# A change to a kernel

A Trainium2 kernel in raw Bass for eight cores. Each change is traced through the code before it is run; then its result is given, and at the end why.

## The inputs

From the reference program:

~~~python
D_MODEL = 1024
BATCH = 4
SEQ = 8192
DEPTH = 1
HEAD_DIM = 64
HEADS_PER_GROUP = 4
DILATED_PATTERNS = ((128, 1), (512, 4), (2048, 16))
N_GROUPS_A = 3
N_HEADS_A = N_GROUPS_A * HEADS_PER_GROUP
ATTN_WIDTH = N_HEADS_A * HEAD_DIM
ATTN_OUT_WIDTH = HEADS_PER_GROUP * HEAD_DIM
ALIBI_SPAN = 8.0
MASK_VALUE = -1e30
CONV_WIDTH = 768
CONV_K = 3
N_BRANCHES = 2
IN_COLS = 3 * ATTN_WIDTH + 3 * CONV_WIDTH + N_BRANCHES * D_MODEL
N_EXPERT_GROUPS = 4
EXPERTS_PER_GROUP = 8
N_EXPERTS = N_EXPERT_GROUPS * EXPERTS_PER_GROUP
TOP_K_WITHIN = 2
EXPERT_FF = 512
RMS_EPS = 1e-6
kernel_name = "hybrid_dilated_attn_shortconv_hmoe_encoder"
def setup_inputs(seed: int = 0) -> dict:
    key = jax.random.key(seed)
    ks = jax.random.split(key, 20)
    f32 = jnp.float32
    D = D_MODEL
    def nrm(k, shape, fan_in):
        return jax.random.normal(k, shape, f32) * (fan_in ** -0.5)
    return {
        "x": jax.random.normal(ks[0], (BATCH, SEQ, D), f32),
        "norm_mix_g": 1.0 + 0.02 * jax.random.normal(ks[1], (DEPTH, D), f32),
        "w_in": nrm(ks[2], (DEPTH, D, IN_COLS), D),
        "b_gate": 0.01 * jax.random.normal(ks[3], (DEPTH, N_BRANCHES * D), f32),
        "conv_w": nrm(ks[4], (DEPTH, CONV_K, CONV_WIDTH), CONV_K),
        "w_attn_out": nrm(ks[5], (DEPTH, ATTN_OUT_WIDTH, D), ATTN_OUT_WIDTH),
        "w_conv_out": nrm(ks[6], (DEPTH, CONV_WIDTH, D), CONV_WIDTH),
        "w_out": nrm(ks[7], (DEPTH, D, D), D),
        "norm_ffn_g": 1.0 + 0.02 * jax.random.normal(ks[8], (DEPTH, D), f32),
        "w_route_group": nrm(ks[9], (DEPTH, D, N_EXPERT_GROUPS), D),
        "b_route_group": 0.01 * jax.random.normal(ks[10], (DEPTH, N_EXPERT_GROUPS), f32),
        "w_route_expert": nrm(ks[11], (DEPTH, D, N_EXPERTS), D),
        "b_route_expert": 0.01 * jax.random.normal(ks[12], (DEPTH, N_EXPERTS), f32),
        "w1": nrm(ks[13], (DEPTH, N_EXPERTS, D, EXPERT_FF), D),
        "w3": nrm(ks[14], (DEPTH, N_EXPERTS, D, EXPERT_FF), D),
        "w2": nrm(ks[15], (DEPTH, N_EXPERTS, EXPERT_FF, D), EXPERT_FF),
        "norm_final_g": 1.0 + 0.02 * jax.random.normal(ks[16], (D,), f32),
    }
~~~

## The kernel

This version passes the check below. Parts that the changes do not touch are left out, as marked.

~~~python
import numpy as np
from contextlib import ExitStack
import concourse.bass as bass
import concourse.mybir as mybir
from concourse.bass_utils import run_bass_kernel_spmd
F32 = mybir.dt.float32
BF16 = mybir.dt.bfloat16
I32 = mybir.dt.int32
AF = mybir.ActivationFunctionType
ALU = mybir.AluOpType
AX = mybir.AxisListType
D = 1024
U = 2048
HALO = 1024
EXT = U + 2 * HALO
NT_EXT = EXT // 128
NT_OWN = U // 128
DIL = (1, 4, 16)
# ... lines 19 to 34 left out
def sl_(start, step, n=128):
    return slice(start, start + (n - 1) * step + 1, step)
# ... lines 37 to 39 left out
class Late:
    def __init__(self, fn):
        self.fn = fn
# ... lines 43 to 48 left out
class Buf:
    __slots__ = ("name", "w", "r", "sem", "cnt", "bar")
    def __init__(self, name, bar=True):
        self.name = name
        self.bar = bar
        self.w = None
        self.r = {}
        self.sem = None
        self.cnt = 0
class Sched:
    CE = ("pe", "act", "dve", "pool")
    ALL = ("pe", "act", "dve", "pool", "sp")
    def __init__(self, nc, es):
        self.nc = nc
        self.es = es
        self.prog = {e: [] for e in self.ALL}
        self.esem = {e: es.enter_context(nc.semaphore("es_" + e)) for e in self.CE}
        self.ecnt = {e: 0 for e in self.CE}
        self.waited = {e: {} for e in self.ALL}
        self.nsem = 0
        self.ninstr = 0
        self.dma_bufs = []
        self.semcache = {}
        self.regs = {}
    def _wait(self, eng, ev):
        if ev is None:
            return
        sem, val = ev
        if eng == "pe" and sem is self.esem["pe"]:
            return
        key = id(sem)
        if self.waited[eng].get(key, 0) >= val:
            return
        self.waited[eng][key] = val
        self.prog[eng].append(("w", None, sem, val))
    def _deps(self, eng, reads, writes):
        for b in reads:
            self._wait(eng, b.w)
        for b in writes:
            self._wait(eng, b.w)
            for ev in list(b.r.values()):
                self._wait(eng, ev)
    def _commit(self, ev, reads, writes):
        sem, val = ev
        for b in reads:
            b.r[id(sem)] = ev
# ... lines 95 to 97 left out
    def op(self, eng, fns, reads=(), writes=()):
        self._deps(eng, reads, writes)
        if not isinstance(fns, (list, tuple)):
            fns = [fns]
        calls = [f(REC) for f in fns]
        for c in calls[:-1]:
            self.prog[eng].append(("i", c, None, 0))
        self.ecnt[eng] += 1
        sem = self.esem[eng]
        self.prog[eng].append(("i", calls[-1], sem, 1))
        ev = (sem, self.ecnt[eng])
        self._commit(ev, reads, writes)
        self.ninstr += len(fns)
        return ev
    def dma(self, q, fn, reads=(), writes=(), sembuf=None):
        self._deps(q, reads, writes)
        b = sembuf
        if b.sem is None:
            if b.name in self.semcache:
                old = self.semcache[b.name]
                b.sem, b.cnt = old.sem, old.cnt
                self.dma_bufs.remove(old)
            else:
                b.sem = self.es.enter_context(self.nc.semaphore("ds%d" % self.nsem))
# ... lines 122 to 125 left out
        self.prog[q].append(("i", fn(REC), b.sem, 16))
        ev = (b.sem, b.cnt)
        self._commit(ev, reads, writes)
        return ev
    def replay(self, eng, e):
        for kind, c, sem, inc in self.prog[eng]:
            if kind == "w":
                e.wait_ge(sem, inc)
            elif kind == "f":
                c(e)
            else:
# ... lines 137 to 151 left out
                if sem is not None:
                    ins.then_inc(sem, inc)
    def reg(self, e, key, ap, hi, mod=1):
# ... lines 155 to 158 left out
    def run(self, eng, fn, reads=()):
        self._deps(eng, reads, ())
        self.prog[eng].append(("f", fn, None, 0))
    def barrier(self, engs=None, skip=()):
        engs = engs or self.ALL
        for e in engs:
            for x in self.CE:
                if self.ecnt[x] > 0:
                    self._wait(e, (self.esem[x], self.ecnt[x]))
        for b in self.dma_bufs:
            if b.bar and b not in skip:
                for e in engs:
                    self._wait(e, (b.sem, b.cnt))
def build_nc(NU):
    nc = bass.Bass("TRN2", target_bir_lowering=False)
    es_outer = ExitStack()
    with es_outer as es:
        S = Sched(nc, es)
        def din(name, shape):
            return nc.dram_tensor(name, list(shape), F32, kind="ExternalInput").ap()
        x_d = din("x", [NU, EXT, D])
# ... lines 180 to 197 left out
        abias_d = din("abias", [128, 3 * 2 * 4 * 128])
# ... lines 199 to 204 left out
        def sb(name, shape, dt):
            return es.enter_context(nc.sbuf_tensor(name, list(shape), dt))
        ident_bf = sb("ident_bf", [128, 128], BF16)
        ones_bf = sb("ones_bf", [128, 64], BF16)
        g1col = sb("g1col", [128, 8], F32)
        g2col = sb("g2col", [128, 8], F32)
# ... lines 211 to 225 left out
        arena = sb("arena", [128, ARENA // 4], F32)
        def view(off, shape, dt):
            n = 1
            for s_ in shape[1:]:
                n *= s_
            esz = 2 if dt == BF16 else 4
            nb = n * esz
            assert off % 4 == 0 and nb % 4 == 0 and off + nb <= ARENA, (off, nb)
            ap = arena[:, off // 4:(off + nb) // 4]
            if dt != F32:
                ap = ap.bitcast(dt)
            if len(shape) == 3:
                ap = ap.rearrange("p (a b) -> p a b", a=shape[1])
            elif len(shape) == 4:
                ap = ap.rearrange("p (a b c) -> p a b c", a=shape[1], b=shape[2])
            return ap
        KB = 1024
        banks = [es.enter_context(nc.psum_tensor("bank%d" % i, [128, 512], F32)) for i in range(8)]
        pb = [Buf("bank%d" % i) for i in range(8)]
# ... lines 245 to 253 left out
        S.dma("pool", lambda e: e.dma_start(out=ident_bf[:, :], in_=ident_d[:, :]), writes=[b_ident], sembuf=b_ident)
        def load_consts():
            for q, b, dst, src in (
                    ("sp", b_const, g1col[:, :], g1_d[:, :]),
                    ("sp", b_const, g2col[:, :], g2_d[:, :]),
                    ("sp", b_const, bgate[:, :], bg_d[:, :]),
                    ("sp", b_const, cwcol[:, :, :], cw_d.rearrange("p (c k) -> p c k", k=3)),
                    ("sp", b_const, br_bc[:, 0:4], brg_d.partition_broadcast(128)),
                    ("sp", b_const, br_bc[:, 4:36], bre_d.partition_broadcast(128)),
                    ("sp", b_const, kbias[:, :], kb_d[:, :]),
                    ("sp", b_const, rc[:, :], rc_d[:, :]),
                    ("pool", b_constp, wr_bf[:, :, 0:4], wrg_d.rearrange("(c p) n -> p c n", p=128)),
                    ("pool", b_constp, wr_bf[:, :, 4:36], wre_d.rearrange("(c p) n -> p c n", p=128))):
                S.dma(q, lambda e, dst=dst, src=src: e.dma_start(out=dst, in_=src), sembuf=b)
            for b in (b_const, b_constp):
                b.w = (b.sem, b.cnt)
        S.op("dve", [lambda e: e.memset(ones_bf[:, :], 1.0), lambda e: e.memset(mhalf[:, :], -0.5)], writes=[b_ones])
        def norm_sq(src_ap, src_bufs, sq_ap, sq_buf, si):
            st = b_stat[si % 64]
            ca = stat_a[:, si % 64:si % 64 + 1]
            S.op("act", lambda e: e.activation(out=sq_ap, in_=src_ap, func=AF.Square, accum_out=ca),
                 reads=src_bufs, writes=[sq_buf, st])
        def norm_rstd(si):
            st = b_stat[si % 64]
            ca = stat_a[:, si % 64:si % 64 + 1]
            cb = stat_b[:, si % 64:si % 64 + 1]
            cc = stat_c[:, si % 64:si % 64 + 1]
            S.op("pool", lambda e: e.tensor_scalar(out=cb, in0=ca, scalar1=1.0 / D, scalar2=1e-6, op0=ALU.mult, op1=ALU.add),
                 reads=[], writes=[st])
            S.op("pool", lambda e: e.tensor_tensor(out=cc, in0=cb, in1=mhalf[:, 0:1], op=ALU.pow), reads=[b_ones], writes=[st])
            return cc, st
        def norm_fin(src_ap, src_bufs, gcol, dst_ap, dst_buf, xn_ap, xn_buf, si, pbank, on_dve=False):
            st = b_stat[si % 64]
            cc = stat_c[:, si % 64:si % 64 + 1]
            if on_dve:
                S.op("dve", lambda e: e.tensor_scalar(out=xn_ap, in0=src_ap, scalar1=cc, scalar2=None, op0=ALU.mult),
                     reads=src_bufs + [st], writes=[xn_buf])
            else:
                S.op("act", lambda e: e.activation(out=xn_ap, in_=src_ap, func=AF.Identity, scale=cc),
                     reads=src_bufs + [st], writes=[xn_buf])
            pt = bank_bf(pbank)
            S.op("pe", [lambda e, c=c: e.transpose(out=pt[:, c, :], in_=xn_ap[:, c * 128:(c + 1) * 128], identity=ident_bf[:, :])
                        for c in range(8)], reads=[xn_buf, b_ident], writes=[pb[pbank]])
            S.op("dve", lambda e: e.tensor_tensor(out=dst_ap, in0=pt[:, :, :], in1=gcol[:, :].unsqueeze(2).to_broadcast([128, 8, 128]), op=ALU.mult),
                 reads=[pb[pbank], b_const], writes=[dst_buf])
        b_wb = Buf("wb", bar=False)
        pc = [0]
        def precast(n):
            if pc[0] >= 3 * NE:
                return
            S._wait("pool", (S.esem["pe"], S.ecnt["pe"]))
            while n > 0 and pc[0] < 3 * NE:
# ... lines 306 to 308 left out
                js = slice(j * 4096, (j + 1) * 4096)
                S.dma("pool", lambda e, ex=ex, js=js: e.dma_start(out=wb_d[ex][:, js], in_=wexp_d[ex][:, js]), sembuf=b_wb)
# ... lines 311 to 340 stand in the diff
            def load_qkv(g):
# ... lines 342 to 372 stand in the diff
            pTs = [view(A3 + i * KB, [128, 512], BF16) for i in range(NSL)]
            Ssb = [view(A3 + 4 * KB + i * 2 * KB, [128, 512], F32) for i in range(NSL)]
            b_pT = [Buf("pT%d" % i) for i in range(NSL)]
# ... lines 376 to 381 stand in the diff
            pbi = 0
            evac_i = 0
            for g in range(3):
                dil = DIL[g]
# ... lines 386 to 392 stand in the diff
                    if evac_i % 2 == 0:
                        S.op("act", lambda e: e.copy(out=dst, in_=src), reads=reads, writes=writes)
                    else:
                        S.op("dve", lambda e: e.tensor_copy(out=dst, in_=src), reads=reads, writes=writes)
                for c in range(2):
# ... lines 398 to 404 stand in the diff
                        S.op("act", lambda e: e.copy(out=q_sb[0:64, c, 0, tb * 512:(tb + 1) * 512], in_=banks[bk][0:64, :]), reads=[pb[bk]], writes=[b_q])
                        S.op("dve", lambda e: e.tensor_copy(out=q_sb[64:128, c, 1, tb * 512:(tb + 1) * 512], in_=banks[bk][64:128, :]), reads=[pb[bk]], writes=[b_q])
                precast(1)
# ... lines 408 to 420 stand in the diff
                for i0 in range(0, len(vlist), 2):
                    if i0 == 8:
                        precast(1)
                    bk = pbi % 4
                    pbi += 1
                    pair = vlist[i0:i0 + 2]
# ... lines 427 to 436 stand in the diff
                    evac(v_sb[:, vl0:vl0 + n, :], banks[bk][:, 0:256 * n].rearrange("p (a b) -> p a b", a=n), [pb[bk]], [b_v])
                if g + 1 < 3:
                    load_qkv(g + 1)
# ... lines 440 to 443 left out
                def emit_S(i):
                    r, j, kk = steps[i]
                    kt = j + kk
                    bk = 2 + (i % NSL)
                    ks = HALO + r + dil * (128 * kt - 64) - kbase
                    qs = r + dil * 128 * j
                    fns = []
# ... lines 451 to 455 left out
                    sl = i % NSL
# ... lines 457 to 462 left out
                def emit_rest(i):
                    r, j, kk = steps[i]
                    kt = j + kk
                    sl = i % NSL
                    vl = vt_local(g, r, kt)
                    nb = 6 + ((i // 2) % 2)
                    fns = []
                    for hp in range(2):
                        for h in (hp, 2 + hp):
                            fns.append(lambda e, h=h, hp=hp, nb=nb: e.matmul(
                                banks[nb][64 * hp:64 * hp + 64, (h // 2) * 128:(h // 2 + 1) * 128], lhsT=v_sb[:, vl, h * 64:(h + 1) * 64],
                                rhs=pTs[sl][:, h * 128:(h + 1) * 128], start=(kk == 0 and h == hp), stop=(kk == 1),
                                skip_group_check=True, tile_position=(0, 64 * hp)))
# ... lines 476 to 491 left out
                emit_S(2)
                for i in range(len(steps)):
# ... lines 494 to 500 stand in the diff
            ybT = view(A1, [128, 6, U], BF16)
            b_attn, b_yb = Buf("attn_T"), Buf("ybT")
            def attn_norm(tb):
                blk = slice(tb * 512, (tb + 1) * 512)
# ... lines 505 to 509 left out
            UW = U + 2
            cg_sb = [view(o, [128, 512], F32) for o in (A1 + 44 * KB + 512, A3 + 22 * KB)]
            cge = view(A1 + 46 * KB + 512, [128, 4], F32)
            c1_sb = [view(A1 + 24 * KB + i * 2 * KB, [128, 512], F32) for i in range(2)]
            u_sb = [view(A1 + 28 * KB + i * 8256, [128, UW], F32) for i in range(2)]
            b_cg = [Buf("cg%d" % i) for i in range(2)]
# ... lines 516 to 530 stand in the diff
                      writes=[b_bun[sl][2]], sembuf=b_bun[sl][2])
                S.dma("pool", lambda e: e.dma_start(out=wg_b[sl].rearrange("p a c n -> p (a c n)"), in_=wgt_d[dcol]),
                      writes=[b_bun[sl][0]], sembuf=b_bun[sl][0])
            def conv_in(c, tb, it):
                wv_ = wcv[c % 2]
# ... lines 536 to 542 stand in the diff
                                                      start=(dc == 0), stop=(dc == 7)) for dc in range(8)]
# ... lines 544 to 553 stand in the diff
                S.op("pe", mm(bC, 0, own, 0, 512), reads=[bwv] + hb, writes=[pb[bC]])
                S.op("act", lambda e: e.copy(out=cg_sb[ss], in_=banks[bA][:, :]), reads=[pb[bA]], writes=[b_cg[ss]])
                S.op("dve", lambda e: e.tensor_tensor(out=uu[:, 1 + tb * 512:513 + tb * 512], in0=cg_sb[ss], in1=banks[bB][:, :], op=ALU.mult),
                     reads=[b_cg[ss], pb[bB]], writes=[b_u[c % 2]])
            def conv_out(c, tb, it):
                ss = it % 2
                c1 = c1_sb[ss]
                uu = u_sb[c % 2]
# ... lines 562 to 564 left out
                S.op("dve", lambda e: e.scalar_tensor_tensor(out=c1, in0=uu[:, o + 1:o + 513], scalar=cwcol[:, c, 1:2], in1=c1, op0=ALU.mult, op1=ALU.add),
                     reads=[b_u[c % 2]], writes=[b_c1[ss]])
                S.op("dve", lambda e: e.scalar_tensor_tensor(out=c1, in0=uu[:, o + 2:o + 514], scalar=cwcol[:, c, 2:3], in1=c1, op0=ALU.mult, op1=ALU.add),
# ... lines 568 to 576 stand in the diff
            load_wcv(1)
            S.dma("pool", lambda e: e.dma_start(out=wout_sb.rearrange("p c n -> p (c n)"), in_=wout_d), writes=[b_wout], sembuf=b_wout)
            its = [(c, tb) for c in range(6) for tb in range(4)]
            for it, (c, tb) in enumerate(its):
                if tb == 1 and 1 <= c < 5:
                    load_wcv(c + 1)
                if c == 5 and tb in (0, 2):
                    load_bundle(tb // 2)
                conv_in(c, tb, it)
                if it > 0:
# ... lines 587 to 620 stand in the diff
                    S.op("pe", [lambda e, c=c: e.matmul(banks[bYB][:, :], lhsT=wco_b[sl][:, c, :], rhs=ybT[:, c, blk],
                                                        start=(c == 0), stop=(c == 5)) for c in range(6)],
# ... lines 623 to 632 stand in the diff
                    S.op("act", lambda e: e.activation(out=g1s, in_=banks[bG1][:, :], func=AF.Sigmoid, bias=bgate[:, 8 + dcol:9 + dcol]),
                         reads=[pb[bG1], b_const], writes=[b_gt[gs + 1]])
                    S.op("dve", lambda e: e.tensor_tensor(out=g0s, in0=g0s, in1=banks[bYA][:, :], op=ALU.mult),
# ... lines 636 to 673 stand in the diff
                norm_sq(acc[ot], [b_xin[ot]], sq4, b_sq4, ot)
                norm_rstd(ot)
            for ot in range(NT_OWN):
                if ot + 3 < NT_OWN:
                    p4_wout(ot + 3)
                if ot + 2 < NT_OWN:
                    norm_sq(acc[(ot + 2) % NXI], [b_xin[(ot + 2) % NXI]], sq4, b_sq4, ot + 2)
                    norm_rstd(ot + 2)
                p4_rest(ot)
                if ot >= 1:
# ... lines 684 to 693 stand in the diff
        w1v = view(KEEP, [128, T], F32)
        w2v = view(KEEP + 128, [128, T], F32)
# ... lines 696 to 699 left out
        off = [0, 0]
        def rv(shape, dt=F32):
# ... lines 702 to 705 left out
            if off[0] + nb > off[1]:
                off[0], off[1] = regions.pop(0)
            assert off[0] + nb <= off[1], (off, nb)
# ... lines 709 to 717 stand in the diff
        c4 = rc[:, 288:292]
        c8 = rc[:, 292:300]
# ... lines 720 to 763 left out
        cmp6 = rv([128, 5])
# ... lines 765 to 774 stand in the diff
        ring8 = arena[:, :].bitcast(mybir.dt.uint8)
        ring_at = lambda r, o, n: ring8[:, bass.ds(r + 2 * o, 2 * n)].bitcast(BF16)
        regs = {}
        def ring_load(j):
# ... lines 779 to 782 left out
            S.dma("sp", lambda e: e.dma_start(out=Late(lambda: ring_at(regs["ld"][1], 0, WROW)),
                                              in_=Late(lambda: wb_d[bass.ds(regs["ld"][0], 1)].rearrange("a p n -> p (a n)")),
                                              cond=Late(lambda: regs["ld"][2])),
                  reads=[b_wb], writes=[b_ring[j % RING]], sembuf=b_ring[j % RING])
        def gather(j):
            S.dma("pool", lambda e: e.indirect_dma_start(out=xg[j % NXG], out_offset=None, in_=xn_d,
                                                         in_offset=bass.IndirectOffsetOnAxis(ap=tok_i[:, j:j + 1], axis=0),
                                                         bounds_check=Late(lambda: NTOK - 1), oob_is_err=False),
                  reads=[b_tok], writes=[b_xg[j % NXG]], sembuf=b_xg[j % NXG])
        S.op("pool", [lambda e, i=i: e.memset(xg[i], 0.0) for i in range(NXG)], writes=b_xg)
        coarse = logits[:, :, 0:4]
        fine = logits[:, :, 4:36].rearrange("p t (g e) -> p t g e", g=4)
        LG = [b_log]
        def bc(ap, n):
# ... lines 797 to 860 left out
        dv(lambda e: e.tensor_reduce(out=q6, in_=cmp6, axis=AX.X, op=ALU.add))
        dv(lambda e: e.scalar_tensor_tensor(out=ek[:, 2:3], in0=q6, scalar=-float(RING), in1=ek[:, 2:3], op0=ALU.mult, op1=ALU.add))
        dv(lambda e: e.tensor_scalar(out=ek[:, 2:3], in0=ek[:, 2:3], scalar1=float(2 * WROW), scalar2=None, op0=ALU.mult))
        S.op("dve", lambda e: e.tensor_copy(out=tab_i, in_=ek), reads=[b_r], writes=[b_tab])
        S.barrier(("sp", "dve", "pool"))
        NEARLY = 3
        for j in range(NEARLY):
            ring_load(j)
        for hf in range(2):
            dv(lambda e, hf=hf: e.tensor_tensor(out=Sv[:, hf * 16:(hf + 1) * 16, :], in0=banks[hf][:, :].rearrange("p (t e) -> p t e", e=NE),
                                                in1=offs.unsqueeze(1).to_broadcast([128, 16, NE]), op=ALU.add), [pb[hf]])
# ... lines 872 to 910 left out
        dv(lambda e: e.tensor_tensor(out=w1v, in0=pg, in1=sg, op=ALU.mult), (), [b_gate])
# ... lines 912 to 918 stand in the diff
        hid = [view(o2 + 4 * KB + i * KB, [128, 512], BF16) for i in range(2)]
        b_hid = [Buf("hid%d" % i) for i in range(2)]
        hT2 = [view(o2 + 6 * KB + i * KB, [128, 4, 128], BF16) for i in range(2)]
        b_hT2 = [Buf("hT2%d" % i) for i in range(2)]
# ... lines 923 to 929 stand in the diff
            S.op("pe", [lambda e, c=c: e.transpose(out=pt[:, c, :], in_=xv[:, c * 128:(c + 1) * 128], identity=ident_bf[:, :]) for c in range(8)],
                 reads=[b_xg[j % NXG], b_ident], writes=[pb[0]])
            S.op("dve", lambda e: e.tensor_tensor(out=xT[j % 3], in0=pt[:, :, :], in1=g2col[:, :].unsqueeze(2).to_broadcast([128, 8, 128]), op=ALU.mult),
# ... lines 933 to 952 left out
        def m_down(j):
            for hf in range(2):
                bk = 4 + 2 * (j % 2) + hf
# ... lines 956 to 964 left out
            S.dma("pool", lambda e: e.indirect_dma_start(out=z_d, out_offset=bass.IndirectOffsetOnAxis(ap=tok2_i[:, j:j + 1], axis=0),
                                                         in_=ys[j % NYS], in_offset=None, bounds_check=Late(lambda: 2 * NTOK - 1), oob_is_err=False),
                  reads=[b_ys[j % NYS], b_tok], sembuf=b_ys[j % NYS])
# ... lines 968 to 986 left out
        S.barrier()
        gF = view(0, [128, D], F32)
        b_gF = Buf("gF")
        S.dma("sp", lambda e: e.dma_start(out=gF, in_=gf_d.partition_broadcast(128)), writes=[b_gF], sembuf=b_gF)
# ... lines 991 to 999 left out
        def c_load(t):
            i = t % NC_
            S.dma("sp", lambda e: e.dma_start(out=xrs[i], in_=x1_d[t * 128:(t + 1) * 128, :]), writes=[b_xr[i]], sembuf=b_xr[i])
            S.dma("sp", lambda e: e.dma_start(out=yas[i].rearrange("p k d -> p (k d)"), in_=z_d[t * 256:(t + 1) * 256, :].rearrange("(p k) d -> p (k d)", k=2)),
                  writes=[b_ya[i]], sembuf=b_ya[i])
# ... lines 1005 to 1015 left out
        for t in range(T):
            if t + 1 < T:
                c_add(t + 1)
            sl = t % 4
# ... lines 1020 to 1022 left out
            S.dma("sp", lambda e, t=t, sl=sl: e.dma_start(out=out_d[t * 128:(t + 1) * 128, :], in_=ost[sl]),
                  reads=[b_ost[sl]], sembuf=b_ost[sl])
            if t + NC_ - 1 < T:
                c_load(t + NC_ - 1)
        for b in S.dma_bufs:
            S._wait("sp", (b.sem, b.cnt))
# ... lines 1029 to 1058 left out
def key_bias(unit_start, seq_len):
    kb = np.zeros((128, NVT_ALL), dtype=np.float32)
    p = np.arange(128)
    for g in range(3):
        dil = DIL[g]
# ... lines 1064 to 1114 left out
        for uu in range(NU):
# ... lines 1116 to 1126 left out
    if NU not in _NC_CACHE:
# ... lines 1128 to 1146 left out
~~~

## The check

Each version is built for the chip and then run in the instruction-level simulator with its race detector on. The run must end, and the outputs must be finite and agree with the reference within bounds. A version can fail by a data race, a semaphore race, a deadlock, NaN or inf, wrong values, a read of memory that it has not written, or a refusal by the build. The simulator fills memory that was never written with NaN and refuses most reads of bytes that still belong to an earlier tile.

## Change 1, to the kernel above

~~~diff
--- before.py
+++ after.py
@@ -311,30 +311,48 @@
             b_wb.w = (b_wb.sem, b_wb.cnt)
         logits = view(198 * KB, [128, NTT, 36], F32)
         b_log = Buf("logits")
+        A1 = 64 * KB
+        A3 = 160 * KB
         NXS = 8
-        xts = [view(64 * KB + i * 4 * KB, [128, D], F32) for i in range(NXS)]
+        hT = view(0, [128, 8, EXT], BF16)
+        b_hT = [Buf("hT%d" % t) for t in range(8)]
         b_xt = [Buf("xt%d" % i) for i in range(NXS)]
-        late_st = []
-        def p1_dma(u, t):
-            S.dma("sp", lambda e: e.dma_start(out=xts[t % NXS], in_=x_d[u, t * 128:(t + 1) * 128, :]),
-                  writes=[b_xt[t % NXS]], sembuf=b_xt[t % NXS])
+        b_xn = [Buf("xn%d" % i) for i in range(4)]
+        b_sq = Buf("sq")
+        b_xin = [Buf("xin%d" % i) for i in range(7)]
+        b_xn4 = [Buf("xn4_%d" % i) for i in range(5)]
+        def zero_q(b):
+            z = view(A1, [128, 2, 2, U], BF16)
+            S.op("dve", lambda e: e.memset(z[64:128, :, 0, :], 0.0), writes=[b])
+            S.op("pool", lambda e: e.memset(z[0:64, :, 1, :], 0.0), writes=[b])
+        def hcol(u, c):
+            return (c + 2048 * u) % EXT
+        def hbuf(u, c0, n):
+            c = hcol(u, c0)
+            return b_hT[c // 512:(c + n - 1) // 512 + 1]
+        class P1:
+            def __init__(self, u, t0, tiles, xts, bxt, xns, bxn, sq, banks_, si0, dve_odd):
+                self.u, self.t0, self.n = u, t0, tiles
+                self.xts, self.bxt, self.xns, self.bxn, self.sq = xts, bxt, xns, bxn, sq
+                self.banks, self.si0, self.dve_odd = banks_, si0, dve_odd
+            def dma(self, i):
+                if i < self.n:
+                    xt, b, t, u = self.xts[i % len(self.xts)], self.bxt[i % len(self.xts)], self.t0 + i, self.u
+                    S.dma("sp", lambda e: e.dma_start(out=xt, in_=x_d[u, t * 128:(t + 1) * 128, :]), writes=[b], sembuf=b)
+            def stat(self, i):
+                if i < self.n:
+                    k = i % len(self.xts)
+                    norm_sq(self.xts[k], [self.bxt[k]], self.sq, b_sq, self.si0 + i)
+                    norm_rstd(self.si0 + i)
+            def fin(self, i):
+                k, m = i % len(self.xts), i % len(self.xns)
+                c = hcol(self.u, (self.t0 + i) * 128)
+                norm_fin(self.xts[k], [self.bxt[k]], g1col, hT[:, :, c:c + 128], b_hT[c // 512], self.xns[m], self.bxn[m],
+                         self.si0 + i, self.banks[i % len(self.banks)], on_dve=self.dve_odd and i % 2 == 1)
         for u in range(NU):
-            if u > 0:
-                S.barrier(skip=late_st)
-            hT = view(0, [128, 8, EXT], BF16)
-            b_hT = [Buf("hT%d" % t) for t in range(8)]
-            xns = [view(108 * KB + i * 2 * KB, [128, D], BF16) for i in range(2)]
-            b_xn = [Buf("xn%d" % i) for i in range(2)]
-            sq = view(124 * KB, [128, D], BF16)
-            b_sq = Buf("sq")
-            if u == 0:
-                for t in range(NXS - 1):
-                    p1_dma(u, t)
-                    if t == 3:
-                        load_consts()
             A1 = 64 * KB
             A3 = 160 * KB
-            wqkv = view(A1 + 48 * KB, [128, 3, 8, 256], BF16)
+            wqkv = view(A1 + 16 * KB, [128, 3, 8, 256], BF16)
             b_wqkv = [Buf("wqkv_%d" % j) for j in range(3)]
             ab_sb = view(A3 + 12 * KB, [128, 6, 512], F32)
             b_ab = Buf("abias")
@@ -342,31 +360,43 @@
                 for j in range(3):
                     S.dma("pool", lambda e, j=j, g=g: e.dma_start(out=wqkv[:, j, :, :].rearrange("p c n -> p (c n)"), in_=wqkv_d[g][j]),
                           writes=[b_wqkv[j]], sembuf=b_wqkv[j])
-            load_qkv(0)
             if u == 0:
+                p1 = P1(0, 0, NT_EXT, [view(128 * KB + i * 4 * KB, [128, D], F32) for i in range(NXS)], b_xt,
+                        [view(96 * KB + i * 2 * KB, [128, D], BF16) for i in range(4)], b_xn, view(104 * KB, [128, D], BF16), (0, 1, 2, 3), 0, True)
+                for t in range(NXS - 1):
+                    p1.dma(t)
+                    if t == 3:
+                        load_consts()
                 S.op("dve", lambda e: e.memset(ones_sq[:, :], 1.0), writes=[b_rc2])
-            for t in range(2):
-                norm_sq(xts[t], [b_xt[t]], sq, b_sq, t)
-                norm_rstd(t)
-            for t in range(NT_EXT):
-                if t + NXS - 1 < NT_EXT:
-                    p1_dma(u, t + NXS - 1)
-                if t + 2 < NT_EXT:
-                    norm_sq(xts[(t + 2) % NXS], [b_xt[(t + 2) % NXS]], sq, b_sq, t + 2)
-                    norm_rstd(t + 2)
-                norm_fin(xts[t % NXS], [b_xt[t % NXS]], g1col, hT[:, :, t * 128:(t + 1) * 128], b_hT[t // 4],
-                         xns[t % 2], b_xn[t % 2], t, t % 2, on_dve=(t % 2 == 1))
-                if t == NT_EXT - NXS:
-                    S.dma("sp", lambda e: e.dma_start(out=ab_sb, in_=abias_d.rearrange("p (a b) -> p a b", a=6)), writes=[b_ab], sembuf=b_ab)
-            S.barrier()
-            if u == 0:
+                b_q0 = Buf("q")
+                zero_q(b_q0)
+                for t in range(2):
+                    p1.stat(t)
+                for t in range(NT_EXT):
+                    p1.dma(t + NXS - 1)
+                    p1.stat(t + 2)
+                    p1.fin(t)
+                    if t == 8:
+                        S._wait("pool", (S.esem["pe"], S.ecnt["pe"]))
+                        load_qkv(0)
+                S.barrier()
                 S.op("dve", [lambda e: e.tensor_copy(out=Lb[:, :], in_=rc[:, 0:128]), lambda e: e.tensor_copy(out=iob[:, :], in_=rc[:, 128:256])],
                      reads=[b_const], writes=[b_rc2])
+            else:
+                b_wqkv = b_wqkv_next
+                S.barrier(skip=b_xin + b_xn4)
             q_sb = view(A1, [128, 2, 2, U], BF16)
-            k_sb = view(A1 + 16 * KB, [128, 2, EXT], BF16)
-            v_sb = view(A1 + 32 * KB, [128, 32, 256], BF16)
-            b_q, b_k, b_v = Buf("q"), Buf("k"), Buf("v")
-            S.op("dve", [lambda e: e.memset(q_sb[64:128, :, 0, :], 0.0), lambda e: e.memset(q_sb[0:64, :, 1, :], 0.0)], writes=[b_q])
+            k_sb = view(A1 + 28 * KB, [128, 2, EXT], BF16)
+            v_sb = view(A1 + 44 * KB, [128, 32, 256], BF16)
+            b_k, b_v = Buf("k"), Buf("v")
+            if u == 0:
+                b_q = b_q0
+            else:
+                b_q = Buf("q")
+                for b in b_xin:
+                    b_q.r[id(b.sem)] = (b.sem, b.cnt)
+                zero_q(b_q)
+            S.dma("sp", lambda e: e.dma_start(out=ab_sb, in_=abias_d.rearrange("p (a b) -> p a b", a=6)), writes=[b_ab], sembuf=b_ab)
             acc_od = view(128 * KB, [128, 4, U], F32)
             b_acc_od = Buf("acc_od")
             NSL = 4
@@ -376,6 +406,10 @@
             b_Ssb = [Buf("Ssb%d" % i) for i in range(NSL)]
             wcv = [view(A3 + 24 * KB + i * 6 * KB, [128, 3, 8, 128], BF16) for i in range(2)]
             b_wcv = [Buf("wcv%d" % i) for i in range(2)]
+            if u > 0:
+                for b in b_xin + b_xn4:
+                    for d in (b_k, b_wcv[0]):
+                        d.r[id(b.sem)] = (b.sem, b.cnt)
             def load_wcv(c):
                 S.dma("pool", lambda e: e.dma_start(out=wcv[c % 2].rearrange("p j c n -> p (j c n)"), in_=wcv_d[c]),
                       writes=[b_wcv[c % 2]], sembuf=b_wcv[c % 2])
@@ -386,7 +420,8 @@
                 bw = b_wqkv
                 kbase = HALO - 64 * dil
                 klen = U + 128 * dil
-                kblocks = [(kbase + o, min(512, klen - o)) for o in range(0, klen, 512)]
+                kcuts = [kbase, 2048, kbase + klen] if u > 0 else [kbase, kbase + klen]
+                kblocks = [(o, min(512, hi - o)) for lo, hi in zip(kcuts, kcuts[1:]) for o in range(lo, hi, 512)]
                 def evac(dst, src, reads, writes):
                     nonlocal evac_i
                     evac_i += 1
@@ -398,7 +433,7 @@
                     for tb in range(4):
                         bk = pbi % 4
                         pbi += 1
-                        t0 = HALO + tb * 512
+                        t0 = hcol(u, HALO + tb * 512)
                         S.op("pe", [lambda e, dc=dc, bk=bk, c=c, t0=t0: e.matmul(banks[bk][:, :], lhsT=wqkv[:, 0, dc, c * 128:(c + 1) * 128],
                                                                               rhs=hT[:, dc, t0:t0 + 512], start=(dc == 0), stop=(dc == 7))
                                     for dc in range(8)], reads=[bw[0], b_hT[t0 // 512]], writes=[pb[bk]])
@@ -408,13 +443,14 @@
                 for c in range(2):
                     if c == 1:
                         precast(1)
-                    for t0, kn in kblocks:
+                    for e0, kn in kblocks:
                         bk = pbi % 4
                         pbi += 1
+                        t0 = hcol(u, e0)
                         S.op("pe", [lambda e, dc=dc, bk=bk, c=c, t0=t0, kn=kn: e.matmul(banks[bk][:, 0:kn], lhsT=wqkv[:, 1, dc, c * 128:(c + 1) * 128],
                                                                               rhs=hT[:, dc, t0:t0 + kn], start=(dc == 0), stop=(dc == 7))
                                     for dc in range(8)], reads=[bw[1]] + b_hT[t0 // 512:(t0 + kn - 1) // 512 + 1], writes=[pb[bk]])
-                        evac(k_sb[:, c, t0 - kbase:t0 - kbase + kn], banks[bk][:, 0:kn], [pb[bk]], [b_k])
+                        evac(k_sb[:, c, e0 - kbase:e0 - kbase + kn], banks[bk][:, 0:kn], [pb[bk]], [b_k])
                 nkt = NVT[g] // dil
                 vlist = [(r, kt) for r in range(dil) for kt in range(nkt)]
                 precast(1)
@@ -427,10 +463,17 @@
                     fns = []
                     for pi, (r, kt) in enumerate(pair):
                         s0 = HALO + r + dil * (128 * kt - 64)
-                        for dc in range(8):
-                            fns.append(lambda e, dc=dc, bk=bk, pi=pi, s0=s0: e.matmul(
-                                banks[bk][:, pi * 256:(pi + 1) * 256], lhsT=hT[:, dc, sl_(s0, dil)],
-                                rhs=wqkv[:, 2, dc, :], start=(dc == 0), stop=(dc == 7)))
+                        if u > 0 and s0 < 2048 <= s0 + 127 * dil:
+                            parts = [(hcol(u, s0), 0, 64), (hcol(u, s0 + 64 * dil), 64, 64)]
+                            assert s0 + 63 * dil < 2048 <= s0 + 64 * dil
+                        else:
+                            parts = [(hcol(u, s0), 0, 128)]
+                        for h0, po, pn in parts:
+                            kw = {} if pn == 128 else dict(tile_position=(0, po), skip_group_check=True)
+                            for dc in range(8):
+                                fns.append(lambda e, dc=dc, bk=bk, pi=pi, h0=h0, po=po, pn=pn, kw=kw: e.matmul(
+                                    banks[bk][po:po + pn, pi * 256:(pi + 1) * 256], lhsT=hT[:, dc, sl_(h0, dil, pn)],
+                                    rhs=wqkv[:, 2, dc, :], start=(dc == 0), stop=(dc == 7), **kw))
                     S.op("pe", fns, reads=[bw[2]] + b_hT, writes=[pb[bk]])
                     vl0 = vt_local(g, pair[0][0], pair[0][1])
                     n = len(pair)
@@ -494,7 +537,7 @@
                     if i + 3 < len(steps):
                         emit_S(i + 3)
                     emit_rest(i)
-                    if i % 10 == 9:
+                    if i % 8 == 7:
                         precast(1)
             S.barrier()
             attn_T = view(A3, [128, 2, U], BF16)
@@ -516,15 +559,16 @@
             b_cge = Buf("cge")
             b_u = [Buf("u%d" % i) for i in range(2)]
             b_c1 = [Buf("c1_%d" % i) for i in range(2)]
-            bo = [A3 + 8 * KB, A3 + 15 * KB, A3 + 24 * KB, A3 + 31 * KB]
-            b_bun = [[Buf("bun%d_%d" % (i, j)) for j in range(3)] for i in range(4)]
+            NBU = 3
+            bo = [A3 + 8 * KB, A3 + 15 * KB, A3 + 24 * KB]
+            b_bun = [[Buf("bun%d_%d" % (i, j)) for j in range(3)] for i in range(NBU)]
             wg_b = [view(o, [128, 2, 8, 128], BF16) for o in bo]
             wao_b = [view(o + 4 * KB, [128, 2, 128], BF16) for o in bo]
             wco_b = [view(o + 4 * KB + 512, [128, 6, 128], BF16) for o in bo]
             wout_sb = view(A1 + 47 * KB, [128, 8, D], BF16)
             b_wout = Buf("wout")
             def load_bundle(dcol):
-                sl = dcol % 4
+                sl = dcol % NBU
                 S.dma("pool", lambda e: e.dma_start(out=wao_b[sl].rearrange("p c n -> p (c n)"), in_=wao_d[dcol]),
                       writes=[b_bun[sl][1]], sembuf=b_bun[sl][1])
                 S.dma("pool", lambda e: e.dma_start(out=wco_b[sl].rearrange("p c n -> p (c n)"), in_=wco_d[dcol]),
@@ -536,7 +580,7 @@
                 bwv = b_wcv[c % 2]
                 ss = it % 2
                 bA, bB, bC = ss, 2 + ss, 4 + ss
-                t0 = HALO + tb * 512
+                t0 = hcol(u, HALO + tb * 512)
                 hb = [b_hT[t0 // 512]]
                 def mm(bk, j, rhs_of, c0, c1):
                     return [lambda e, dc=dc: e.matmul(banks[bk][:, c0:c1], lhsT=wv_[:, j, dc, :], rhs=rhs_of(dc),
@@ -544,10 +588,14 @@
                 own = lambda dc: hT[:, dc, t0:t0 + 512]
                 uu = u_sb[c % 2]
                 if tb == 0:
-                    edge = lambda dc: hT[:, dc, HALO - 1:HALO + U + 1:U + 1]
-                    S.op("pe", mm(6, 1, edge, 0, 2) + mm(6, 2, edge, 2, 4), reads=[bwv, b_hT[1], b_hT[6]], writes=[pb[6]])
+                    cl, cr = hcol(u, HALO - 1), hcol(u, HALO + U)
+                    c0_, st_ = min(cl, cr), abs(cr - cl)
+                    edge = lambda dc: hT[:, dc, c0_:c0_ + st_ + 1:st_]
+                    S.op("pe", mm(6, 1, edge, 0, 2) + mm(6, 2, edge, 2, 4), reads=[bwv, b_hT[cl // 512], b_hT[cr // 512]], writes=[pb[6]])
                     S.op("act", lambda e: e.copy(out=cge[:, 0:2], in_=banks[6][:, 0:2]), reads=[pb[6]], writes=[b_cge])
-                    S.op("dve", lambda e: e.tensor_tensor(out=uu[:, 0:UW:UW - 1], in0=cge[:, 0:2], in1=banks[6][:, 2:4], op=ALU.mult),
+                    il = 0 if cl < cr else 1
+                    S.op("dve", [lambda e: e.tensor_tensor(out=uu[:, 0:1], in0=cge[:, il:il + 1], in1=banks[6][:, 2 + il:3 + il], op=ALU.mult),
+                                 lambda e: e.tensor_tensor(out=uu[:, UW - 1:UW], in0=cge[:, 1 - il:2 - il], in1=banks[6][:, 3 - il:4 - il], op=ALU.mult)],
                          reads=[b_cge, pb[6]], writes=[b_u[c % 2]])
                 S.op("pe", mm(bA, 1, own, 0, 512), reads=[bwv] + hb, writes=[pb[bA]])
                 S.op("pe", mm(bB, 2, own, 0, 512), reads=[bwv] + hb, writes=[pb[bB]])
@@ -568,9 +616,8 @@
                      reads=[b_u[c % 2]], writes=[b_c1[ss]])
                 S.op("dve", lambda e: e.tensor_tensor(out=ybT[:, c, o:o + 512], in0=c1, in1=banks[4 + ss][:, :], op=ALU.mult),
                      reads=[b_c1[ss], pb[4 + ss]], writes=[b_yb])
-            NXI = 11
-            b_xin = [Buf("xin%d" % i) for i in range(NXI)]
-            acc = [view(128 * KB + i * 4 * KB, [128, D], F32) for i in range(8)] + [view(96 * KB + i * 4 * KB, [128, D], F32) for i in range(3)]
+            NXI = 7
+            acc = [view(o * KB, [128, D], F32) for o in (96, 100, 104, 64, 68, 72, 76)]
             def load_xin(ot):
                 S.dma("sp", lambda e: e.dma_start(out=acc[ot % NXI], in_=x_d[u, HALO + ot * 128:HALO + (ot + 1) * 128, :]),
                       writes=[b_xin[ot % NXI]], sembuf=b_xin[ot % NXI])
@@ -587,34 +634,44 @@
                     conv_out(*its[it - 1], it - 1)
                 if 4 <= it < 8:
                     attn_norm(it - 4)
-                if it % 2 == 1 and it < 22:
+                if it % 2 == 1:
                     precast(1)
             conv_out(*its[-1], len(its) - 1)
             S.barrier()
-            def mcol(tok):
-                return tok if tok < 1024 else 3072 + (tok - 1024)
+            mrg = view(128 * KB, [128, 8, U], BF16)
+            if u + 1 < NU:
+                xm = [view((96 + 4 * i) * KB, [128, D], F32) for i in range(3)]
+                xs_ = [view(o * KB, [128, D], BF16) for o in (108, 182)]
+                sqm = view(191 * KB, [128, D], BF16)
+                p1 = P1(u + 1, 16, 8, xm, b_xt[0:3], xs_, b_xn[0:2], sqm, (7,), 32, False)
+                for i in range(3):
+                    p1.dma(i)
             b_mrg = [Buf("mrg%d" % i) for i in range(4)]
             gts = [view(A1 + 24 * KB + i * 2 * KB, [128, 512], F32) for i in range(4)]
             b_gt = [Buf("gt%d" % i) for i in range(4)]
             it4 = 0
             load_bundle(2)
             for dcol in range(8):
-                sl = dcol % 4
-                if dcol + 3 < 8:
-                    load_bundle(dcol + 3)
+                sl = dcol % NBU
+                if 2 <= dcol + 2 < 8 and dcol > 0:
+                    load_bundle(dcol + 2)
                 for tb in range(4):
-                    if tb % 2 == 1:
+                    if tb == 1 or (tb == 3 and dcol < 4):
                         precast(1)
-                    if tb == 2:
-                        for ot in ((dcol, dcol + 8) if dcol < NXI - 8 else (dcol,)):
-                            load_xin(ot)
                     blk = slice(tb * 512, (tb + 1) * 512)
-                    oblk = slice(HALO + tb * 512, HALO + (tb + 1) * 512)
-                    mc = mcol(tb * 512)
-                    ps = 4 * (it4 % 2)
+                    ob0 = hcol(u, HALO + tb * 512)
+                    oblk = slice(ob0, ob0 + 512)
                     gs = 2 * (it4 % 2)
+                    bYA, bYB, bG0, bG1 = [(4 * it4 + i) % 7 for i in range(4)]
+                    if u + 1 < NU and it4 < 24:
+                        if it4 % 3 == 0:
+                            p1.stat(it4 // 3)
+                        if it4 % 3 == 2:
+                            p1.fin(it4 // 3)
+                            p1.dma(it4 // 3 + 3)
+                    if it4 in (26, 28, 30):
+                        load_xin((it4 - 26) // 2)
                     it4 += 1
-                    bYA, bYB, bG0, bG1 = ps, ps + 1, ps + 2, ps + 3
                     S.op("pe", [lambda e, h=h: e.matmul(banks[bYA][:, :], lhsT=wao_b[sl][:, h, :], rhs=attn_T[:, h, blk],
                                                         start=(h == 0), stop=(h == 1)) for h in range(2)],
                          reads=[b_bun[sl][1], b_attn], writes=[pb[bYA]])
@@ -623,10 +680,10 @@
                          reads=[b_bun[sl][2], b_yb], writes=[pb[bYB]])
                     S.op("pe", [lambda e, dc=dc: e.matmul(banks[bG0][:, :], lhsT=wg_b[sl][:, 0, dc, :], rhs=hT[:, dc, oblk],
                                                           start=(dc == 0), stop=(dc == 7)) for dc in range(8)],
-                         reads=[b_bun[sl][0], b_hT[2 + tb]], writes=[pb[bG0]])
+                         reads=[b_bun[sl][0], b_hT[ob0 // 512]], writes=[pb[bG0]])
                     S.op("pe", [lambda e, dc=dc: e.matmul(banks[bG1][:, :], lhsT=wg_b[sl][:, 1, dc, :], rhs=hT[:, dc, oblk],
                                                           start=(dc == 0), stop=(dc == 7)) for dc in range(8)],
-                         reads=[b_bun[sl][0], b_hT[2 + tb]], writes=[pb[bG1]])
+                         reads=[b_bun[sl][0], b_hT[ob0 // 512]], writes=[pb[bG1]])
                     g0s, g1s = gts[gs], gts[gs + 1]
                     S.op("act", lambda e: e.activation(out=g0s, in_=banks[bG0][:, :], func=AF.Sigmoid, bias=bgate[:, dcol:dcol + 1]),
                          reads=[pb[bG0], b_const], writes=[b_gt[gs]])
@@ -636,38 +693,42 @@
                          reads=[pb[bYA]], writes=[b_gt[gs]])
                     S.op("dve", lambda e: e.tensor_tensor(out=g1s, in0=g1s, in1=banks[bYB][:, :], op=ALU.mult),
                          reads=[pb[bYB]], writes=[b_gt[gs + 1]])
-                    S.op("dve", lambda e: e.tensor_tensor(out=hT[:, dcol, mc:mc + 512], in0=g0s, in1=g1s, op=ALU.add),
+                    S.op("dve", lambda e: e.tensor_tensor(out=mrg[:, dcol, blk], in0=g0s, in1=g1s, op=ALU.add),
                          reads=[b_gt[gs], b_gt[gs + 1]], writes=[b_mrg[tb]])
             S.barrier()
             h2T = [view(A3 + i * 2 * KB, [128, 8, 128], BF16) for i in range(3)]
             b_h2T = [Buf("h2T%d" % i) for i in range(3)]
-            xns4 = [view(A3 + 6 * KB + i * 2 * KB, [128, D], BF16) for i in range(3)]
-            sq4 = view(A3 + 16 * KB, [128, D], BF16)
-            b_xn4 = [Buf("xn4_%d" % i) for i in range(3)]
-            b_sq4 = Buf("sq4")
+            xns4 = [view(o * KB, [128, D], BF16) for o in (184, 186, 188, 193, 195)]
+            sq4 = view(191 * KB, [128, D], BF16)
+            b_sq4 = b_sq
             def p4_wout(ot):
-                mc = mcol(ot * 128)
                 for half in range(2):
                     bk = (ot % 2) * 2 + half
                     hs = slice(half * 512, (half + 1) * 512)
-                    S.op("pe", [lambda e, dcol=dcol: e.matmul(banks[bk][:, :], lhsT=hT[:, dcol, mc:mc + 128],
+                    S.op("pe", [lambda e, dcol=dcol: e.matmul(banks[bk][:, :], lhsT=mrg[:, dcol, ot * 128:(ot + 1) * 128],
                                                               rhs=wout_sb[:, dcol, hs], start=(dcol == 0), stop=(dcol == 7))
                                 for dcol in range(8)], reads=[b_mrg[ot // 4], b_wout], writes=[pb[bk]])
                     S.op("dve", lambda e: e.tensor_tensor(out=acc[ot % NXI][:, hs], in0=banks[bk][:, :], in1=acc[ot % NXI][:, hs], op=ALU.add),
                          reads=[pb[bk]], writes=[b_xin[ot % NXI]])
             def p4_rest(ot):
-                i = ot % 3
-                norm_fin(acc[ot % NXI], [b_xin[ot % NXI]], g2col, h2T[i], b_h2T[i], xns4[i], b_xn4[i], ot, 4 + ot % 2)
+                i = ot % 5
+                norm_fin(acc[ot % NXI], [b_xin[ot % NXI]], g2col, h2T[ot % 3], b_h2T[ot % 3], xns4[i], b_xn4[i], ot, 4 + ot % 2)
                 r0 = u * U + ot * 128
                 S.dma("sp", lambda e: e.dma_start(out=xn_d[r0:r0 + 128, :], in_=xns4[i]), reads=[b_xn4[i]], sembuf=b_xn4[i])
                 S.dma("sp", lambda e: e.dma_start(out=x1_d[r0:r0 + 128, :], in_=acc[ot % NXI]), reads=[b_xin[ot % NXI]], sembuf=b_xin[ot % NXI])
             def p4_router(ot):
-                bk = 6 + (ot % 2)
+                bk = 7
                 S.op("pe", [lambda e, dc=dc: e.matmul(banks[bk][:, 0:36], lhsT=h2T[ot % 3][:, dc, :], rhs=wr_bf[:, dc, :],
                                                       start=(dc == 0), stop=(dc == 7)) for dc in range(8)],
                      reads=[b_h2T[ot % 3], b_constp], writes=[pb[bk]])
                 S.op("dve", lambda e: e.tensor_tensor(out=logits[:, u * NT_OWN + ot, :], in0=banks[bk][:, 0:36], in1=br_bc[:, :], op=ALU.add),
                      reads=[pb[bk], b_const], writes=[b_log])
+            for ot in range(3, NXI):
+                load_xin(ot)
+            if u + 1 < NU:
+                p1 = P1(u + 1, 24, 8, [view((166 + 4 * i) * KB, [128, D], F32) for i in range(4)], b_xt[0:4], xs_, b_xn[0:2], sqm, (6,), 40, False)
+                for i in range(4):
+                    p1.dma(i)
             for ot in range(3):
                 p4_wout(ot)
             for ot in range(2):
@@ -684,10 +745,16 @@
                     p4_router(ot - 1)
                 if ot >= 1 and ot + NXI - 1 < NT_OWN:
                     load_xin(ot + NXI - 1)
-                if u + 1 < NU and 6 <= ot < 6 + NXS - 1:
-                    p1_dma(u + 1, ot - 6)
+                if u + 1 < NU:
+                    if ot % 2 == 0:
+                        p1.stat(ot // 2)
+                    else:
+                        p1.fin(ot // 2)
+                        p1.dma(ot // 2 + 4)
+                    if ot == 6:
+                        b_wqkv = b_wqkv_next = [Buf("wqkv_%d" % j) for j in range(3)]
+                        load_qkv(0)
             p4_router(NT_OWN - 1)
-            late_st = b_xin + b_xn4
         assert pc[0] == 3 * NE
         T = NTT
         KEEP = 196 * KB
@@ -709,9 +776,9 @@
             v = view(off[0], shape, dt)
             off[0] += nb
             return v
-        regions = [(72 * KB, 111 * KB), (120 * KB, 174 * KB)]
+        regions = [(128 * KB, 160 * KB), (80 * KB, 92 * KB), (92 * KB, 128 * KB), (160 * KB, 178 * KB)]
         NXG = 4
-        xg = [view(174 * KB + i * 2 * KB, [128, D], BF16) for i in range(NXG)]
+        xg = [view(184 * KB + i * 2 * KB, [128, D], BF16) for i in range(NXG)]
         b_xg = [Buf("xg%d" % i, bar=False) for i in range(NXG)]
         iota = rc[:, 128:256]
         j128 = rc[:, 256:288]
@@ -765,10 +832,13 @@
         q6 = rv([128, 1])
         slot_f = rv([128, 2, T])
         slot_i = rv([128, 2, T], I32)
+        while regions[0][0] < 92 * KB:
+            regions.pop(0)
         off[0] = off[1]
         Boh = rv([128, T, 128], BF16)
         Aoh = rv([128, T, 3, NTK], BF16)
         Boh2 = rv([128, T, 128], BF16)
+        off[0] = off[1]
         Aoh2 = rv([128, T, 3, NTK], BF16)
         b_ring = [Buf("ring%d" % i, bar=False) for i in range(RING)]
         WB = 2 * WROW
@@ -912,7 +982,7 @@
         dv(lambda e: e.tensor_tensor(out=w2v, in0=pg, in1=w1v, op=ALU.subtract), (), [b_gate])
         S.barrier()
         o2 = RING * WROW * 2
-        xT = [view(182 * KB + i * 2 * KB, [128, 8, 128], BF16) for i in range(3)]
+        xT = [view(168 * KB + i * 2 * KB, [128, 8, 128], BF16) for i in range(3)]
         b_xT = [Buf("xT%d" % i) for i in range(3)]
         sas = [view(o2 + i * 2 * KB, [128, 512], F32) for i in range(2)]
         b_sa = [Buf("sa%d" % i) for i in range(2)]
@@ -923,7 +993,7 @@
         NYS = 4
         ys = [view(o2 + 8 * KB + i * 4 * KB, [128, D], F32) for i in range(NYS)]
         b_ys = [Buf("ys%d" % i) for i in range(NYS)]
-        assert o2 + 24 * KB <= 174 * KB
+        assert o2 + 24 * KB <= 168 * KB
         def m_xT(j):
             pt = bank_bf(0)
             xv = xg[j % NXG]
~~~

### Trace

1. The hunks in order.
- Setup: shared `b_hT`, `b_xt`, `b_xn`, `b_sq`, `b_xin` (7) and `b_xn4` (5); `zero_q`; `hcol` wraps hT columns by 2048 per unit; class `P1`.
- Unit start: `wqkv` moves to A1+16 KB; P1 runs up front only for u=0; unit 1 gets `S.barrier(skip=b_xin + b_xn4)`.
- Attention: `k_sb` moves to A1+28 KB and `v_sb` to A1+44 KB; reader entries are added to `b_q`, `b_k`, `b_wcv[0]`; key blocks are cut at 2048; V matmuls split into 64+64 partitions; precast every 8 steps.
- Convolution: three bundle slots, `hcol` indices, edge pair split in two.
- `acc` becomes 7 slots at 96, 100, 104, 64, 68, 72, 76 KB.
- Merge: `mrg` at 128 KB; banks rotate over 0..6; next-unit P1 uses bank 7 and `xm`; `load_xin` at it4 26, 28, 30.
- Output phase: `xns4`, `sq4`, router bank 7, P1 on bank 6, `load_qkv(0)` at ot 6.
- Routing: `regions`, `xg` and `xT` move.

2. Unit count. 4×8192 tokens over units of 2048 give 16 units, two per core. The 32-tile split (`hf * 16`) agrees. So NU=2, and `u + 1 < NU` holds for u=0.

3. Up-front P1, u=0. `xts` is at 128–160 KB, `xns` at 96–104, `sq` at 104–106, zeroed q at 64–80, wqkv at 80–92 (3·8·256·2 = 12 KB). All are disjoint. Banks 0–3 are tracked by `pb`. A barrier follows. Clean.

4. Does the hT ring hold the right columns? For u=1, `hcol(1, 2048)` = 4096 % 4096 = 0, and extended tile 16 goes to column 0. Extended tiles 0..15 of unit 1 sit at 2048..4095, where unit 0 kept its tiles 16..31. The merge P1 fills columns 0..1023 while unit 0's merge reads 1024..3071. Output-phase P1 fills 1024..2047 after the barrier, and `p4_wout` now reads `mrg`. No overlap.

5. Key blocks and V tiles over the wrap. With dil=1, kbase=960 and klen=2176, the cuts are 960, 2048, 3136, so no block crosses the wrap. For a crossing V tile at dil=4, r=0: s0 = 1024+4(128kt−64), and kt=2 gives 1792. 1792+63·4=2044 < 2048 and 1792+256=2048, so the assert holds. At dil=16, kt=1, r=0: s0=2048 gives one part; kt=0 gives s0=0, ending at 2032, also one part. At dil=1, kt=8: s0=1984, and 1984+64=2048. The output halves start at partitions 0 and 64, matching `tile_position=(0, po)`. Each half's start matmul clears only its own quadrants, as the Trainium skill page on PSUM measures.

6. Precast count, since `assert pc[0] == 3 * NE` is a build check. Per unit: attention has 4 calls × 3 groups plus 32 steps/8 × 3 = 24; convolution has odd it of 24 = 12; merge has 8 + 4 = 12. The total is 48, and two units give 96 = 3·32. The old schedule gave 12+9+11+16 = 48 also. The count matches.

7. Convolution layout. ybT is at 64–88, c1 at 88–92, u_sb at 92–108.125, cg at 108.5–110.5 and 182–184, wout at 111–127, attn_T at 160–168, and bundles at 168–174, 175–181, 184–190. Bundle 2 overlays wcv slot 0 and is loaded only after the barrier. For unit 1, cl=3071 and cr=1024. The step is 2047, element 0 is the right edge, and `il`=1 selects the left one. Correct.

8. Merge layout, u=0. `gts` is at 88–96, `xm` at 96–108, `xs_` at 108–110 and 182–184, `sqm` at 191–193, and mrg at 128–160, where acc_od is already dead. Banks (4·it4+i)%7 never reach 7. These are disjoint from one another.

9. What separates `xm` from `acc` inside this phase? `xm[0]` is `view(96 * KB)` under `b_xt[0]`. `acc[0]` is also 96 KB, under `b_xin[0]`. The pairs at 100 and 104 KB coincide too. There is no barrier between the P1 work and `if it4 in (26, 28, 30): load_xin(...)`.
 - P1 trips: tiles 0, 3, 6 use `xm[0]`. `dma(3)` is emitted at it4=2, `dma(6)` at it4=11, `dma(7)` at it4=14. `stat(6)` is at it4=18, `fin(6)` at it4=20, and `fin(7)` on `xm[1]` at it4=23.
 - At it4=26, `load_xin(0)` emits an sp DMA with `writes=[b_xin[0]]`. `_deps` looks only at `b_xin[0].w` and `.r`. In unit 0 this Buf has no earlier use, so w is None, r is empty and no wait is appended.

10. Could an earlier wait on sp cover it? The sp program after the merge barrier is: `dma(0..2)`; `dma(3)` waiting on the ACT read in `fin(0)`; and so on up to `dma(7)`, which waits on `fin(4)`'s read of `xm[1]`. `dma(8)` and later fail `if i < self.n`. Bundles and precasts are on pool. The next sp item is `load_xin(0)`, so the strongest ACT value that sp has seen is that of `fin(4)`. `stat(6)` and `fin(6)` come later on ACT, and both read 96–100 KB. Being emitted at it4=26 adds no wait on sp.

11. The write side is open as well. `dma(6)` writes the same 4 KB under `b_xt[0]`'s semaphore, and sp never waits for that before `load_xin(0)`. The Trainium skill's DMA page says two DMAs on one queue are not ordered in their writes and that the completion semaphore is the ordering. `load_xin(1)` against `xm[1]` (tile 7) and `load_xin(2)` against `xm[2]` (tile 5) have the same gap. Lines 122–125 of `dma` are left out, but its shown arguments carry only `b_xin`.

12. Remaining places. In the output phase `acc[3..6]` is at 64–80 after a barrier. P1 `xts` is at 166–182, beside h2T at 160–166. `xns4` ends at 197 KB, below logits at 198. wqkv at 80–92 is free. For unit 1 the skipped DMAs are put into `b_q`, `b_k` and `b_wcv[0]`, which cover 64–80, 92–108 and 184–190; the 193–197 part meets wcv slot 1 only after later barriers. In routing, the lines that size most `rv` tiles are left out.

13. Weighing. The V split, ring and precast count close. The aliased 96–108 KB does not: on every schedule nothing orders three input DMAs of unit 0 against the P1 loads and ACT reads of the same bytes. Wrong values could follow from it, but the race detector should report the unordered accesses first. The forecast is a data race in unit 0's merge phase.

Verdict before the run: it fails with a data race (chance of passing: 5 in 100).

### Result

The version failed with a data race.

~~~text
RaceCondition: Single-core race (core 0)
WRITE(arena) without proper synchronization with prior op WRITE(arena) that updates ds1 to 112, but this WRITE only waited on ds1 >= 96. Both are SDMA packets (numbered per (queue, engine) ring, over the whole run, in the order their producers registered them): prior is packets on HWDGE queue of SP (qSPDynamicHW) engines 0,1,2,3,4,5,6,7,8,9,10,11,12,13,14,15 (#47 on engine 0); current is packets on HWDGE queue of SP (qSPDynamicHW) engines 0,1,2,3,4,5,6,7,8,9,10,11,12,13,14,15 (#49 on engine 0): same ring (engine 0), but no packet from #47 up to (not including) #49 carries DMB or WB, and a bit  [cut]
Prior Instruction I-32614 :  SP DMACopy out=[dt.float32@arena_set+24576:[[51840, 128], [1, 1024]]] in=[dt.float32@x_set+7077888:[[1024, 128], [1, 1024]]] queue=qSPDynamicHW mode=Copy oob_is_err=True cce_op=AluOpType.bypass single_packet=False ant_dge_precooked=True  update:S[ds1]+=16
Current Instruction I-32618 :  SP DMACopy out=[dt.float32@arena_set+24576:[[51840, 128], [1, 1024]]] in=[dt.float32@x_set+1048576:[[1024, 128], [1, 1024]]] queue=qSPDynamicHW mode=Copy oob_is_err=True cce_op=AluOpType.bypass single_packet=False ant_dge_precooked=True  update:S[ds28]+=16
~~~

## Trying a fix

Steps 9 to 11 found it. Offset 24576 is `xm[0]` and `acc[0]` at 96 KB; row 6912 is unit 1's tile 22, `dma(6)`, raising ds1 to 112; row 1024 is `load_xin(0)` on ds28, after only ds1 >= 96. The message is cut. Slots 1 and 2 need the same ordering.

~~~diff
--- before.py
+++ after.py
@@ -671,4 +671,5 @@
                             p1.dma(it4 // 3 + 3)
                     if it4 in (26, 28, 30):
+                        S._deps("sp", (), [b_xt[(it4 - 26) // 2]])
                         load_xin((it4 - 26) // 2)
                     it4 += 1
~~~

Before each of the three loads, sp now waits for the last P1 load of the aliased slot and for its last ACT read, `fin(6)`, `fin(7)` or `fin(5)`. All were emitted earlier, so no wait cycle arises, and no bytes or calls are added. The remaining risk is a second fault hidden behind this one, in the skipped stores at unit 1's start or in the moved routing regions, where lines are left out. The printed layouts favour a pass. Chance of passing: 77 in 100.

The patched version failed with a data race.

~~~text
RaceCondition: Single-core race (core 0)
WRITE(arena) without proper synchronization with prior op READ(arena) that updates ds35 to 112, but this WRITE only waited on ds35 >= 96. The prior op is SDMA packets on HWDGE queue of SP (qSPDynamicHW) engines 0,1,2,3,4,5,6,7,8,9,10,11,12,13,14,15 (#142 on engine 0).
Prior Instruction I-32870 :  SP DMACopy out=[dt.bfloat16@xn_rows_set+3407872:[[1024, 128], [1, 1024]]] in=[dt.bfloat16@arena_set+94208:[[103680, 128], [1, 1024]]] queue=qSPDynamicHW mode=Copy oob_is_err=True cce_op=AluOpType.bypass single_packet=False ant_dge_precooked=True  update:S[ds35]+=16
Current Instruction I-31086 :  PL Memset out=[dt.bfloat16@arena_set+94208:[[103680, 128], [1, 1024]]] mode=Const constant=0 
~~~

### A second try, on top of the first

The first cause held: its race is gone, and one that it hid shows. Offset 94208 in bf16 is 184 KB, `xns4[0]`. Row 3328 is unit 1, ot 10, whose store raises ds35 to 112. The current instruction is the Pool memset of `xg[0]`, which the change moved to 184 KB. Its `writes=b_xg` name nothing of `b_xn4`, and the printed partial barrier comes later. With 96 as the strongest count Pool had seen, the stores of ot 10 and ot 15 are both unordered with it. `xg[1]` and `xg[2]` lie on `xns4[1]` and `xns4[2]`, and `xns4[4]`, 195 to 197 KB, overlaps `w1v` at 196 KB. The moved regions also cover `acc[0..2]` and `h2T`. A repair must order all routing writes after the output phase, so one full barrier before the routing tiles fits.

~~~diff
--- before.py
+++ after.py
@@ -760,4 +760,5 @@
         T = NTT
         KEEP = 196 * KB
+        S.barrier()
         w1v = view(KEEP, [128, T], F32)
         w2v = view(KEEP + 128, [128, T], F32)
~~~

Every engine now waits for the last compute counts and for all tracked DMAs, the stores on `b_xn4` and `b_xin` among them, before the memset and the first routing write. All those counts come from earlier instructions, so no deadlock arises, and `precast` counts and space are unchanged. A further fault could sit in the left-out routing layout, where ring slots, regions and `xT` share the arena, or in the values; the printed parts show none. Chance of passing: 80 in 100.

The patched version passed the check.

The run confirms that both races are gone; the patched version was not run on a chip. The patch cures them but orders more than needed. "A repair must order all routing writes" is too strong: only writes to bytes that are still in use need it, and Pool and DVE writes behind the printed partial barrier have it already. Moving the memset behind that barrier would cure the reported race. Whether another write in front of it meets such bytes rests on left-out lines. "All tracked DMAs" is also too wide: `if b.bar and b not in skip` passes over `b_wb`. The full barrier also holds PE and ACT, which the reported race does not ask for.

## Why change 1 failed

Rule, from `_deps`: waits follow the Buf object, not the address. For bytes reused under a second Buf, a barrier that holds the later access's engine and does not pass over the first Buf, the first Buf's events, or another chain of waits that reaches them gives the order. The Trainium skill's DMA page adds that DMAs on one queue are not ordered in their writes.

The old kernel had no P1 tiles in flight during the merge. Its `xg`, at 174–182 KB, missed its `xns4` at 166–172 KB. It did overlap `sq4` at 176–178 KB, but Pool's wait in `norm_rstd` for the ACT square covered that, and it still covers `sq4` under `xg[3]`. No such wait covers the last stores, which only read `xns4`.

A chip could be harmed. SP can issue `load_xin(0)` right after `p1.dma(7)`, before `stat(6)` and `fin(6)` read tile 6. Pool could zero `xns4` rows before their store to `xn_d` has read them (neither was run).

The trace in hindsight. Steps 9 to 11 decided the first race: they named the pair and the missing wait. Packets #47 and #49 leave one place for `dma(7)`. The result settles step 11's doubt about the hidden lines of `dma`, which add no such wait. The gaps at `load_xin(1)` and `load_xin(2)` are real by the printed lines, though no message reported them; the patched version covers both.

Step 12 missed the second race. It set `xns4` against logits but not against the `xg` memset at 184–192 KB, although those addresses are printed, and the run after the first try reported it. Step 6 rested on the left-out definition of `steps`; the build's assert on `pc[0]` shows only that the calls suffice, since `precast` stops at `3 * NE` and extra calls would pass too.

To carry over. When a change prefetches into bytes that another tracked buffer later reuses within the same barrier interval, or moves a buffer onto bytes that another one still uses, list every Buf object for each address range. Then check that each later write, a memset as well as a DMA, is ordered after the earlier writes, loads and compute outputs alike, and the last readers, stores included, directly or through other waits.
